# A change to a kernel

A Trainium2 kernel in raw Bass. Each change is traced through the code before it is run; then its result is given, and at the end why.

## The inputs

From the reference program:

~~~python
D_MODEL = 1024
BATCH = 1
SEQ = 512
DEPTH = 1
CONV_CH = D_MODEL // 2
CONV_WIDTH = 31
MLA_HEADS = 8
QK_NOPE = D_MODEL // 16
QK_ROPE = D_MODEL // 32
V_DIM = D_MODEL // 16
Q_LORA = 3 * D_MODEL // 8
KV_LORA = D_MODEL // 4
N_BRANCH = 2
IN_COLS = 2 * CONV_CH + Q_LORA + KV_LORA + QK_ROPE + N_BRANCH * D_MODEL
MEM_LEN = 256
X_HEADS = 4
X_HEAD_DIM = D_MODEL // 8
D_FF = 4 * D_MODEL
Q_BLOCK = 128
ROPE_THETA = 10000.0
EPS = 1e-6
CHUNK = 128
A_WIDTH = D_MODEL
A_GROUPS = 8
A_GROUP_DIM = A_WIDTH // A_GROUPS
N_HEADS = 16
HEAD_DIM = 64
B_WIDTH = N_HEADS * HEAD_DIM
DILATED_PATTERNS = ((128, 1), (512, 4), (2048, 16))
BLOCK = 128
N_BRANCHES = 2
NEG_INF = -1e30
IN_COLS_2 = 3 * A_WIDTH + 4 * B_WIDTH + N_BRANCHES * D_MODEL
_drawn_inputs = setup_inputs
def setup_inputs(seed=0):
    out = dict(first_inputs(seed))
    for name, value in second_inputs(seed + 1).items():
        if name != "x":
            out[name + "_2"] = value
    return out
def setup_inputs(seed=0):
    import zlib
    import numpy as np
    out = dict(_drawn_inputs(seed))
    spreads = {}
    factors = {'norm_mix_g': 6.6,
     'conv_b': 3.83,
     'conv_ln_g': 6.507,
     'conv_ln_b': 7.825,
     'q_norm_g': 8.0,
     'kv_norm_g': 8.0,
     'norm_xattn_g': 8.0,
     'norm_mem_g': 8.0,
     'norm_mlp_g': 8.065,
     'final_norm_g': 2.682,
     'b_s_2': 8.232,
     'g_v_2': 25.124}
    for name, (base, spread) in spreads.items():
        noise = np.random.default_rng([zlib.crc32(name.encode()), seed]).standard_normal(out[name].shape)
        drawn = base * np.exp(spread * noise) if base else spread * noise
        out[name] = __import__('jax').numpy.asarray(drawn.astype(out[name].dtype))
    for name, factor in factors.items():
        out[name] = (out[name] * factor).astype(out[name].dtype)
    return out
~~~

## The kernel

This version passes the check below. Parts that the changes do not touch are left out, as marked.

~~~python
from contextlib import ExitStack
import numpy as np
import concourse.bass as bass
from concourse import mybir
F32 = mybir.dt.float32
F32R = mybir.dt.float32r
I32 = mybir.dt.int32
ALU = mybir.AluOpType
ACT = mybir.ActivationFunctionType
AX_X = mybir.AxisListType.X
P = 128
S = 512
D = 1024
DT = D // P
QT = S // P
# ... lines 16 to 49 left out
NORMS = [("mix", 0), ("q", 3), ("kv", 2), ("conv", 4), ("mem", 0), ("xattn", 8), ("mlp", 8), ("second", 0),
         ("final", 0)]
ADDED = ["q", "kv", "conv", "xattn", "mlp"]
NORM_NO = {n: k for k, (n, _) in enumerate(NORMS)}
BROADCAST = ["q", "kv", "conv", "mlp", "second", "final"]
BC_NO = {n: k for k, n in enumerate(BROADCAST)}
# ... lines 56 to 63 left out
SPLITS = [("mix", 8, 0), ("q", 3, 1), ("kv", 2, 1), ("xattn", 8, 0), ("mlp", 8, 0), ("raw", 8, 0),
          ("second", 8, 1)]
U0, NORMED0, _t, _m = {}, {}, 0, 0
for _name, _n, _normed in SPLITS:
    U0[_name], NORMED0[_name] = _t, _m
# ... lines 69 to 97 left out
def build(nc, a, out):
    ctx = ExitStack()
    with ctx:
        def sem(name):
            return ctx.enter_context(nc.semaphore(name))
        def sb(name, shape, dt=F32, stack=ctx):
            return stack.enter_context(nc.sbuf_tensor(name, shape, dt))
# ... lines 105 to 107 left out
        sc = [bank("sc0"), bank("sc1"), bank("sc2")]
        tr = [bank("tr0"), bank("tr1")]
# ... lines 110 to 126 left out
        xtok = sb("xtok", [P, QT, D], stack=s2)
# ... lines 128 to 137 left out
        s2.enter_context(nc.sbuf_tensor("low_xul", [P, DT // 2, S], F32))
# ... lines 139 to 162 left out
        ident = sb("ident", [P, P])
        ones = sb("ones", [P, P])
        cols = sb("cols", [P, NVEC])
        both = sb("both", [P, DT])
# ... lines 167 to 178 left out
        ta, tb, tc, td, te = (sb(n, [P, S]) for n in ("ta", "tb", "tc", "td", "te"))
# ... lines 180 to 185 left out
        std, rstd = small[:, 4:8], small[:, 8:12]
# ... lines 187 to 195 left out
        oh = sb("oh", [P, 4, S], F32R, st)
        ol = sb("ol", [P, 4, S], F32R, st)
        pa = sb("pa", [P, 1280], stack=st)
        pb = sb("pb", [P, 384], stack=st)
        st.close()
        st = ExitStack()
        vrows = sb("vrows", [P, P], stack=st)
        crows = sb("crows", [TAPS, CONV], stack=st)
        st.close()
        st = ExitStack()
        xq = sb("xq", [P, XH, S], stack=st)
        xk = sb("xk", [P, XH, MEM], stack=st)
        xv = sb("xv", [P, 2, XH * XD], stack=st)
        st.close()
        ya = sb("ya", [P, PAIRS, S])
        ybh, ybl = uh, ul
        ql, kl = uh[:, PAIRS - 1, :], ul[:, PAIRS - 1, :]
        pts = sb("pts", [P, 640])
        rbc = sb("rbc", [P, S])
        nlog = sb("nlog", [P, S])
        atok = sb("atok", [P, QT, P])
        cq = gates[:, 11:16, :]
        acc, z = conv[:, 0:CT, 0:S], conv[:, 1:CT + 1, :]
        ws, bsb = ya[:, PAIRS - 1, 0:P], ya[:, PAIRS - 1, P:2 * P]
        mlp_scale = logit[:, 0:S]
        mem_work = ya[:].rearrange("p f s -> p (f s)")[:, 0:D]
        fin = ya[:].rearrange("p f s -> p (f s)").rearrange("p (q n) -> p q n", q=QT)
        out_gain, row_sq = logit[:, 0:D], small[:, 40:48]
        gate_std, gate_rstd, gate_sq = small[:, 32:36], small[:, 36:40], small[:, 40:48]
        sq_total = logit[:, 0:S]
        TOTAL = {"q": pt[:, 0:S], "kv": vtok[:].rearrange("p q d -> p (q d)")}
        conv_total = ta
        sum_h, sum_x1 = qt, kt
        AV_BANKS = ((sc[0], sc[1], sc[2], ob), (lin[0], lin[1], tr[0], tr[1]))
        AV_WORK = ((ta, tb), (te, bias))
# ... lines 231 to 237 stand in the diff
        hi_made, lo_made = sem("hi_made"), sem("lo_made")
        chunk_entered = sem("chunk_entered")
        lin_ready = sem("lin_ready")
        lin_freed = [sem("lin0_freed"), sem("lin1_freed")]
        pool_made, table_made = sem("pool_made"), sem("table_made")
        start_made = sem("start_made")
        xt_ready, xt_copied = sem("xt_ready"), sem("xt_copied")
        vec_ready, vec_copied = sem("vec_ready"), sem("vec_copied")
        trig_arg, trig_made = sem("trig_arg"), sem("trig_made")
        sq_made, sq_summed = sem("sq_made"), sem("sq_summed")
        std_made, rstd_made, diag_made, bc_ready = (sem(n) for n in ("std_made", "rstd_made", "diag_made", "bc_ready"))
        u_made, u_high, u_low = sem("u_made"), sem("u_high"), sem("u_low")
        kr_ready, kr_placed = sem("kr_ready"), sem("kr_placed")
        z_made, tap_done = sem("z_made"), sem("tap_done")
        vtr_ready, vtok_placed = sem("vtr_ready"), sem("vtok_placed")
        bias_made = sem("bias_made")
        second_scores_ready = sem("second_scores_ready")
        probs_scaled, turned_ready = sem("probs_scaled"), sem("turned_ready")
        turned_act, turned_dve = sem("turned_copied_scalar"), sem("turned_copied_vector")
        scores_ready, logits_made, probs_made = sem("scores_ready"), sem("logits_made"), sem("probs_made")
        rden_made, o_high, o_low = sem("rden_made"), sem("o_high"), sem("o_low")
        mean_ready, centred = sem("mean_ready"), sem("centred")
        y_norm, y_tanh, y_made, y_high, y_low = (sem(n) for n in ("y_norm", "y_tanh", "y_made", "y_high", "y_low"))
        m_made, m_high, m_low = sem("merged_made"), sem("merged_high"), sem("merged_low")
        mt_ready = sem("mt_ready")
        xv_ready, xv_placed = sem("xv_ready"), sem("xv_placed")
        xs_ready, xmax_made, xp_made, xrden_made, xp_scaled = (
            sem(n) for n in ("xs_ready", "xmax_made", "xp_made", "xrden_made", "xp_scaled"))
        xpt_ready, xpt_act, xpt_dve = sem("xpt_ready"), sem("xpt_copied_scalar"), sem("xpt_copied_vector")
        xo_ready, xo_high, xo_low = sem("xo_ready"), sem("xo_high"), sem("xo_low")
        f_sq, f_high, f_low = sem("f_sq"), sem("f_high"), sem("f_low")
        x1_made = sem("x1_made")
        g_square, g_poly, g_tanh = sem("gelu_square"), sem("gelu_poly"), sem("gelu_tanh")
        rbc_made = sem("rbc_made")
        values_ready, values_taken = sem("values_ready"), sem("values_taken")
# ... lines 273 to 293 left out
        gain_landed, rows_ready, rows_added, row_squared, row_base, row_gained, row_std, row_rstd = (
            sem(n) for n in ("gain_landed", "rows_ready", "rows_added", "row_squared", "row_base", "row_gained",
                             "row_std", "row_rstd"))
        vector_steps, pool_steps = sem("vector_steps"), sem("pool_steps")
        def wait(eng, s, v):
            if not isinstance(v, int) or v > 0:
                eng.wait_ge(s, v)
        def now(eng, v):
            return v if isinstance(v, int) else eng.snap(eng.to_reg(v))
        def phase(name, per_c=0, per_j=0, i=None):
            return Idx(CHUNK0[name], per_c, i), Idx(JOB0[name], per_j, i)
        def col(name, k=0):
            return cols[:, COL[name] + k:COL[name] + k + 1]
        def evacuated(eng, j):
            eng.wait_ge(lin_freed[j.slot(2)], (j + 2).half())
        def chain(eng, s):
            done = [0]
            def step(ins):
                done[0] += 1
                ins.then_inc(s, 1)
                eng.wait_ge(s, done[0])
            return step
        BC_READ = {n: (u_made, NORMED0[n] + k) for n, k in (("q", 3), ("kv", 2))}
        BC_READ.update(conv=(y_norm, CT), mlp=(mlp_scaled, 1), second=(rbc_made, 1),
                       final=(x1_made, DT))
        NTOK = {}
        WIDTH = {"q": QLORA, "kv": KVLORA, "conv": CONV}
        NTILES = dict(NORMS)
        SPLIT_TILES = {n: k for n, k, _ in SPLITS}
        SLOTS = {"mlp": (qt, kt)}
        KEYS = [P * (q + 1) for q in range(QT)]
        LOFF = [0, 128, 384, 768]
        SBANK = [(0, 0), (0, 128), (1, 0), (2, 0)]
        SCORES_AT = [1, 1, 2, 3]
        FIRST, SECOND = [tr[0], tr[0], tr[1], ob], [sc[0], sc[0], sc[1], sc[2]]
        X_BANKS = ((sc[0], sc[1]), (sc[2], ob))
# ... lines 330 to 335 stand in the diff
        FIRST_WEIGHTS = ([pa[:, 0:512], pa[:, 512:896], pa[:, 896:1152], pa[:, 1152:1280]],
                         [pt[:, 0:512], pt[:, 512:896], pb[:, 0:256], pb[:, 256:384]])
        block = ctx.enter_context(nc.Block())
        @block.sync
        def _(sp):
            def view(w):
                return w.rearrange("(k p) m -> p k m", p=P)
            def place(c, k, m):
                at = now(sp, (c + -1).v())
                if not isinstance(at, int):
                    sp.wait_ge(lo_made, 1)
                wait(sp, lo_made, at)
                return raw[:, c.slot(2), 0:k * m].rearrange("p (k m) -> p k m", k=k)
            def load(c, w, first, k, m):
                src = view(w)[:, :, bass.ds(now(sp, first), m)]
                sp.dma_start(place(c, k, m), src).then_inc(raw_landed[c.slot(2)], 16)
            def load_rope(c, w, first, rope, k):
                half = ROPE // 2
                src, second, front = (view(w)[:, :, bass.ds(now(sp, at), n)] for at, n in
                                      ((first, 96), (rope + half, half), (rope, half)))
                dst = place(c, k, P)
                sp.dma_start(dst[:, :, 0:96], src).then_inc(raw_landed[c.slot(2)], 16)
                sp.dma_start(dst[:, :, 96:96 + half], second).then_inc(swapped_landed, 16)
                sp.dma_start(dst[:, :, 96 + half:P], front).then_inc(swapped_landed, 16)
            def stream(name, w, first, k, m):
                with sp.Fori(0, COUNTS[name][0] // 4) as i:
                    c, _ = phase(name, 4, 0, i)
                    for n in range(4):
                        load(c + n, w, first + m * n + (m * 4) * i, k, m)
            w_in, w_in2 = a["w_in"][0], a["w_in_2"][0]
            for name, n in VECS:
                v = a[name] if len(a[name].shape) == 1 else a[name][0]
                sp.dma_start(vrows[COL[name]:COL[name] + n, :], v.rearrange("(n p) -> n p", p=P))\
                    .then_inc(vecs_landed, 16)
            c, _ = phase("latent")
            sp.wait_ge(x_landed[QT - 1], 16)
# ... lines 372 to 398 left out
            for m, (kind, n) in enumerate(W_ORDER):
# ... lines 400 to 419 left out
            for i in range(PAIRS):
                c = phase("pairs")[0] + 7 * i
                for m, first in enumerate((3, 4, 0, 2, 6, 7, 8)):
# ... lines 423 to 444 left out
        def _(pool):
            step = chain(pool, pool_steps)
            step(pool.memset(ident[:], 0.0))
            pool.affine_select(out=ident[:], in_=ident[:], compare_op=ALU.not_equal, fill=1.0, base=0,
# ... lines 449 to 483 left out
            with pool.Fori(0, DT) as f:
                for n, (total, part) in enumerate(((sum_h, ta), (sum_x1, tb))):
# ... lines 486 to 495 left out
        def _(pe):
# ... lines 497 to 530 left out
            def turn_tile(dst, src, n=QT, idt=ident):
                for q in range(n):
                    ins = pe.transpose(dst[:, q * P:(q + 1) * P], src(q), idt[:])
                return ins
            def sum_total(name):
                pe.wait_ge(std_made, NORM_NO[name])
                pe.wait_ge(sq_added, ADD0[name] + NTILES[name] - 1)
                for q in range(NTOK.get(name, S) // P):
                    ins = pe.matmul(tr[1][:, q:q + 1], TOTAL.get(name, sq_total)[:, q * P:(q + 1) * P], ones[:, 0:1],
                                    start=q == 0, stop=True, skip_group_check=True)
                ins.then_inc(sq_summed, 1)
            def broadcast(name):
# ... lines 543 to 547 left out
                pe.matmul(tr[0][:, 0:n], ones[:], te[:, 0:n], start=True, stop=True).then_inc(bc_ready, 1)
            def sum_added(*totals):
                for k, total in enumerate(totals):
                    for q in range(QT):
                        ins = pe.matmul(tr[1][:, 4 * k + q:4 * k + q + 1], total[:, q * P:(q + 1) * P], ones[:, 0:1],
                                        start=(k == 0 and q == 0), stop=True, skip_group_check=True)
                ins.then_inc(added_summed, 1)
            def scores(n):
                wait(pe, logits_made, n.times(4, 1))
                for q in range(QT):
                    b, o = SBANK[q]
                    ins = pe.matmul(sc[b][:, o:o + KEYS[q]], qt[:, q * P:(q + 1) * P], kt[:, 0:KEYS[q]],
                                    start=True, stop=True)
                    if q:
                        ins.then_inc(scores_ready, 1)
            def scores_of_two(n0):
                wait(pe, logits_made, n0.times(4, 1))
                for q in range(QT):
                    o, n, tok = SBANK[q][1], KEYS[q], slice(q * P, (q + 1) * P)
                    for t, (queries, keys) in enumerate(((qh, kh), (ql, kh), (qh, kl))):
                        for banks, rows, ready in ((FIRST, slice(0, 64), scores_ready),
                                                   (SECOND, slice(64, P), second_scores_ready)):
                            ins = pe.matmul(banks[q][:, o:o + n], queries[rows, tok], keys[rows, 0:n],
                                            start=t == 0, stop=t == 2)
                            if q and t == 2:
                                ins.then_inc(ready, 1)
            def turn_rows(n, banks, rows):
                for q in rows:
                    wait(pe, probs_scaled, n.times(4, q + 1))
                    for kb in range(q + 1):
                        b, o = banks[kb]
                        ins = pe.transpose(b[:, o + (q - kb) * P:o + (q - kb + 1) * P],
                                           logit[:, LOFF[q] + kb * P:LOFF[q] + (kb + 1) * P], ident[:])
                if QT - 1 in rows:
                    ins.then_inc(turned_ready, 1)
            def weigh_both(n1, weights, placed=None):
                wait(pe, turned_act, n1.times(1, 1))
                if placed is not None:
                    wait(pe, turned_dve, placed)
                for kb in range(QT):
                    for p in range(2):
                        rows = slice(64 * p, 64 * p + 64)
                        ins = pe.matmul(ob[rows, kb * P:S], vtok[:, kb, rows], weights[p][kb], start=kb == 0,
                                        stop=kb == QT - 1)
                ins.then_inc(ob_ready, 1)
            pe.wait_ge(pool_made, 1)
            pe.wait_ge(start_made, 1)
            def turn_normed(q, f):
# ... lines 596 to 607 stand in the diff
                    pe.transpose(tr[0][:, 0:NVEC], vrows[0:NVEC, :], ident[0:NVEC, 0:NVEC]).then_inc(vec_ready, 1)
                pe.wait_ge(x_landed[q], 16)
                pe.wait_ge(xn_made, q + 1)
                for f in range(DT - 2):
                    ins = turn_normed(q, f)
                    if q == QT - 1:
                        ins.then_inc(xt_ready, 1)
            turn_late(DT - 2)
            c, j = phase("latent")
            for m in range(6):
                if m == 0:
# ... lines 619 to 639 stand in the diff
            pe.wait_ge(xt_copied, DT)
            c, j = phase("conv")
            for m in range(8):
                job(c + m, j + m, DT, uh, ul)
                if m == 0:
                    evacuated(pe, Idx(JOB0["latent"] + 5))
                    pe.wait_ge(start_made, SEL_MADE)
                    pe.matmul(sc[0][:], sel[64:128, :], logit[64:128, 0:S], start=True, stop=True).then_inc(kr_ready, 1)
                if m == 1:
                    broadcast("kv")
            pe.wait_ge(u_low, U0["kv"] + 2)
            pe.wait_ge(kr_placed, 1)
            def head(c, j, n, p):
                job(c, j, 3, cqh, cql)
                job(c + 1, j + 1, 2, ckh, ckl)
                def score():
                    placed = now(pe, n.times(1, 1))
                    evacuated(pe, j)
                    pe.wait_ge(keys_placed, placed)
                    if p:
                        wait(pe, turned_act, n.times(1, 0))
                    scores(n)
                def turn_values():
                    evacuated(pe, j + 1)
                    turn_tile(tr[0], lambda kb: td[:, kb * P:(kb + 1) * P]).then_inc(vtr_ready, 1)
                def turn_first():
                    wait(pe, vtok_placed, n.times(1, 1))
                    turn_rows(n, TURNED[1], (0, 1, 2))
                between = {1: turn_first, 3: lambda: turn_rows(n, TURNED[1], (3,))}
                if p:
                    between[7] = lambda: weigh_both(n, FIRST_WEIGHTS)
                job(c + 2, j + 2, DT, uh, ul, between={2: score, 5: turn_values})
                job(c + 3, j + 3, DT, uh, ul, between=between)
            with pe.Fori(0, HEADS // 2) as i:
                c, j = phase("heads", 8, 8, i)
                head(c, j, Idx(0, 2, i), 0)
                head(c + 4, j + 4, Idx(1, 2, i), 1)
            def sum_conv():
                pe.wait_ge(conv_added, CT - 1)
                pe.wait_ge(turned_act, HEADS)
                pe.matmul(sc[0][:], ones[:], conv_total[:], start=True, stop=True).then_inc(mean_ready, 1)
# ... lines 681 to 689 left out
            def turn_memory(f):
# ... lines 691 to 693 left out
                turn_tile(sc[f % 3], lambda q: memtok[:, q, f * P:(f + 1) * P], 2).then_inc(mt_ready, 1)
            c, j = phase("w_out")
            for m, (kind, n) in enumerate(W_ORDER):
# ... lines 697 to 711 left out
            def x_turn(hd):
                for b in range(2):
                    pe.wait_ge(xp_scaled, 2 * hd + b + 1)
                    wait(pe, (xpt_act, xpt_dve)[b], hd)
                    for q in range(2):
                        for kb in range(2):
                            ins = pe.transpose(tr[b][:, kb * 256 + q * P:kb * 256 + (q + 1) * P],
                                               xp[:, hd % 2, 2 * b + q, kb * P:(kb + 1) * P], ident[:])
# ... lines 720 to 728 left out
            job(c, j, DT, xuh, xul, before=tiles_of(u_low, U0["xattn"]))
# ... lines 730 to 761 left out
            for m in range(4):
                job(c + m, j + m, DT, uh, ul, before=tiles_of(u_low, U0["mlp"]) if m == 0 else None)
# ... lines 764 to 785 left out
            def token_products(c, m, q, ready):
                bank = AV_BANKS[m // 4][q]
                slot, tok = (c + m).slot(4), slice(q * P, (q + 1) * P)
                for k in range(2):
                    f, at = 2 * (m % 4) + k, slice(512 * k, 512 * k + 512)
                    if ready is values_ready and m < 4 and q == 0:
                        pe.wait_ge(u_low, U0["raw"] + f + 1)
# ... lines 793 to 834 left out
            def pair(c, j, g):
# ... lines 836 to 841 left out
                def turn_mixing():
                    pe.wait_ge(ws_masked, g + 1)
                    pe.wait_ge(turned_act, HEADS + 2 * g + 1)
                    pe.transpose(tr[0][:, 0:P], ws, ident[:]).then_inc(wst_ready, 1)
                def mix():
# ... lines 847 to 849 left out
                    for q in range(QT):
                        ins = pe.matmul(tr[1][:, q * P:(q + 1) * P], atok[:, q, :], wst[:],
                                        start=True, stop=True)
                    ins.then_inc(mix_ready, 1)
                job(c, j, DT, vh, vl, before=tiles_of(u_low, U0["second"]) if g == 0 else None)
# ... lines 855 to 861 left out
                job(c + 6, j + 6, DT, vh, vl, between={0: mix, 3: lambda: weigh_pair(g)})
# ... lines 863 to 868 left out
            def turn_residual(f):
# ... lines 870 to 872 left out
                turn_tile(tr[f % 2], lambda q: h[:, f, q * P:(q + 1) * P]).then_inc(fin_ready, 1)
# ... lines 874 to 883 left out
            def token_rows(m, q):
                bank = ((sc[0], sc[1], sc[2], ob), (lin[0], lin[1], tr[0], tr[1]))[m // 4][q]
# ... lines 886 to 910 left out
        def _(act):
            for q in range(QT):
                act.dma_start(xtok[:, q, :], a["x"][0][q * P:(q + 1) * P, :]).then_inc(x_landed[q], 16)
# ... lines 914 to 916 left out
            def split(c):
# ... lines 918 to 926 left out
                act.activation(wh[:, c.slot(4), 0:size], raw[:, c.slot(2), 0:size], ACT.Copy).then_inc(hi_made, 1)
# ... lines 928 to 941 left out
                act.activation(dst, src[:, 0:n], ACT.Square).then_inc(sq_made, 1)
            def norm_std(name):
                if NTILES[name]:
                    act.wait_ge(sq_summed, SUMMED[name])
                wait(act, rstd_made, NORM_NO[name])
                n = NTOK.get(name, S) // P
                act.activation(std[:, 0:n], tr[1][:, 0:n], ACT.Sqrt, bias=eps,
                               scale=1.0 / WIDTH.get(name, D)).then_inc(std_made, 1)
            def norm_high(name, dst):
                for f in range(SPLIT_TILES[name]):
                    u = U0[name] + f
                    act.wait_ge(u_made, NORMED0[name] + f + 1)
                    act.activation(dst[:, f, :], (tc, td)[u % 2][:], ACT.Copy).then_inc(u_high, 1)
            def gain_high(dst, src, gain):
                act.activation(dst, src, ACT.Identity, scale=gain).then_inc(u_high, 1)
            def exps(n):
                for q in range(QT):
                    wait(act, logits_made, n.times(4, q + 1 + 1))
                    p = logit[:, LOFF[q]:LOFF[q] + KEYS[q]]
                    act.activation(p, p, ACT.Exp, bias=nmax[:, q:q + 1], scale=-1.0, accum_out=den[:, q:q + 1])\
                        .then_inc(probs_made, 1)
            def o_split(f, at):
                wait(act, ob_ready, f.times(1, 1))
                act.activation(oh[:, at, :], ob[:], ACT.Copy).then_inc(o_high, 1)
            def copy_first_keys(n, p):
                wait(act, turned_ready, n.times(1, 1))
                act.activation(WEIGHTS[p][0], TURNED[p][0][0][:], ACT.Copy).then_inc(turned_act, 1)
            act.wait_ge(start_made, 2)
            act.activation(small[:, 2:3], eps, ACT.Sqrt)
            def x_deviation(q):
                act.wait_ge(xsq_made, q + 1)
                act.activation(std[:, q:q + 1], x_sq[:, q:q + 1], ACT.Sqrt, bias=eps, scale=1.0 / D)\
                    .then_inc(x_std if q < QT - 1 else std_made, 1)
            for q in range(QT):
                act.wait_ge(x_landed[q], 16)
# ... lines 977 to 988 stand in the diff
                if m < 5:
# ... lines 990 to 999 stand in the diff
                    act.activation(trig[64:128, :], kt[64:128, :], ACT.Sin).then_inc(trig_made, 1)
            norm_high("q", cqh)
            norm_std("kv")
            c, j = phase("conv")
            for m in range(8):
                split(c + (m + 2))
                if m % 2 == 0:
                    to(j + m, z[:, m // 2, PAD:PAD + S], ACT.Copy, scale=0.5)
                else:
                    wait(act, z_made, m // 2 - 1)
                    to(j + m, (logit[:, 512:1024], pt[:, 0:512])[(m // 2) % 2], ACT.Tanh, scale=0.5)
                if m == 2:
                    norm_high("kv", ckh)
            def head(c, j, n, p, g):
                split(c + 3)
                act.activation(kt[0:64, :], read(j + 1)[0:64, :], ACT.Copy).then_inc(keys_placed, 1)
                to(j + 1, td[:], ACT.Copy)
                split(c + 4)
                exps(n)
                wait(act, rden_made, n.times(1, 1))
                for q in range(QT):
                    at = logit[:, LOFF[q]:LOFF[q] + KEYS[q]]
                    act.activation(at, at, ACT.Copy, scale=rden[:, q:q + 1]).then_inc(probs_scaled, 1)
                wait(act, vtr_ready, n.times(1, 1))
                act.activation(vtok[:, :, VD * p:VD * p + VD], tr[0][:].rearrange("p (q d) -> p q d", q=QT)[:, :, NOPE:P],
                               ACT.Copy).then_inc(vtok_placed, 1)
                to(j + 2, gates[:, g, :], ACT.Tanh, scale=0.5)
                split(c + 5)
                wait(act, turned_ready, n.times(1, 1))
                act.activation(FIRST_WEIGHTS[p][0], sc[0][:], ACT.Copy)
                act.activation(FIRST_WEIGHTS[p][1], sc[1][:, 0:384], ACT.Copy)
                act.activation((pa[:, 896:1280], pb[:])[p], sc[2][:, 0:384], ACT.Copy).then_inc(turned_act, 1)
                split(c + 6)
            def two_heads(c, j, n, f, at):
                head(c, j, n, 0, 4 * at)
# ... lines 1035 to 1051 left out
            for t in range(CT + 1):
# ... lines 1053 to 1057 left out
                if t:
                    act.wait_ge(y_made, t)
                    act.activation(yh[:, t - 1, :], (tc, td)[(t - 1) % 2][:], ACT.Copy).then_inc(y_high, 1)
# ... lines 1061 to 1063 left out
            for m in range(4):
# ... lines 1065 to 1071 left out
                if m == 2:
                    act.wait_ge(memsq_made, 2)
                    act.wait_ge(rstd_made, NORM_NO["mem"])
                    act.activation(std[:, 0:2], mem_sq, ACT.Sqrt, bias=eps, scale=1.0 / D).then_inc(std_made, 1)
                if m == 3:
                    act.wait_ge(rstd_made, NORM_NO["mem"] + 1)
                    for q in range(2):
                        act.activation(memtok[:, q, :], memtok[:, q, :], ACT.Copy, scale=mem_rstd[:, q:q + 1])\
                            .then_inc(mem_scaled, 1)
                for f in (2 * m, 2 * m + 1):
                    act.wait_ge(m_made, f + 1)
                    act.activation(uh[:, f, :], (tc, td)[f % 2][:], ACT.Copy).then_inc(m_high, 1)
            c, j = phase("w_out")
            for m, (kind, n) in enumerate(W_ORDER):
# ... lines 1086 to 1091 left out
                for f in MEM_TURNS.get(m, {}).values():
                    act.wait_ge(mt_ready, f + 1)
                    act.activation(memh[:, f, :], sc[f % 3][:, 0:MEM], ACT.Identity, scale=col("norm_mem_g", f))\
                        .then_inc(mem_high, 1)
                if kind == "k":
                    to(j + m, xk[:, n, :], ACT.Copy, n=MEM)
# ... lines 1098 to 1104 left out
            def x_copied(hd):
                act.wait_ge(xpt_ready, 2 * hd + 1)
                act.activation(X_TURNED[hd][:, :, 0:256], tr[0][:].rearrange("p (k q) -> p k q", k=2), ACT.Copy)\
                    .then_inc(xpt_act, 1)
            def x_high(hd):
                act.wait_ge(xo_ready, hd + 1)
                act.activation(xoh[:, hd, :], X_OUT[hd][:], ACT.Copy).then_inc(xo_high, 1)
            c, j = phase("xq")
            for m in range(XH):
# ... lines 1114 to 1121 left out
                to(j + m, xq[:, m, :], ACT.Copy, scale=CROSS_Q_SCALE)
# ... lines 1123 to 1128 left out
            act.activation(xv[:, 0, :], lin[0][:], ACT.Copy).then_inc(xv_placed, 1)
# ... lines 1130 to 1140 left out
            def up(half, trip):
                c, j = phase(f"up{half}", 4, 4, trip)
                f = Idx(16 * half, 4, trip)
                for m in range(4):
# ... lines 1145 to 1147 left out
                    act.activation(fh[:, 4 * trip + m, :], (tc, td)[m % 2][:], ACT.Copy).then_inc(f_high, 1)
# ... lines 1149 to 1176 left out
            def av_take(n, q):
                k = 4 * n + q
                act.wait_ge(av_ready, k + 1)
                act.activation(av_slot(n, q), AV_BANKS[n][q][:].rearrange("p (g d) -> p g d", g=4), ACT.Copy,
# ... lines 1181 to 1195 left out
            def normed_high(*tiles):
                for f in tiles:
                    act.wait_ge(u_made, NORMED0["second"] + f + 1)
                    act.activation(vh[:, f, :], (tc, td)[(U0["second"] + f) % 2][:], ACT.Copy).then_inc(u_high, 1)
            def value_take(n, q):
                act.wait_ge(values_ready, 4 * n + q + 1)
                act.activation(gb[:, 4 * n:4 * n + 4, q * P:(q + 1) * P],
                               AV_BANKS[n][q][:].rearrange("p (g d) -> p g d", g=4), ACT.Copy,
# ... lines 1204 to 1210 left out
            act.activation(std[:], final_sq[:], ACT.Sqrt, bias=eps).then_inc(std_made, 1)
# ... lines 1212 to 1248 left out
            for i in range(PAIRS):
# ... lines 1250 to 1252 left out
                act.activation(qh[:], read(j)[:], ACT.Copy, scale=DILATED_Q_SCALE).then_inc(qk_high, 1)
                split(c + 3)
                act.activation(kh[:], read(j + 1)[:], ACT.Copy).then_inc(qk_high, 1)
# ... lines 1256 to 1269 left out
                act.activation(wst[:], tr[0][:, 0:P], ACT.Copy).then_inc(wst_placed, 1)
# ... lines 1271 to 1275 left out
                act.activation(ybh[:, i, :], tc[:], ACT.Copy).then_inc(yb_high, 1)
# ... lines 1277 to 1280 left out
            for m in range(DT):
# ... lines 1282 to 1284 left out
                act.activation(vh[:, m, :], ya[:, m, :], ACT.Copy).then_inc(ya_high, 1)
            c, _ = phase("proj_a")
            act.wait_ge(ya_low, DT)
            for m in range(DT):
                split(c + (m + 2))
                act.wait_ge(m_made, DT + m + 1)
                act.activation(uh[:, m, :], (tc, td)[m % 2][:], ACT.Copy).then_inc(m_high, 1)
                act.wait_ge(fin_ready, m + 1)
                act.activation(fin[:, :, m * P:(m + 1) * P], tr[m % 2][:].rearrange("p (q n) -> p q n", q=QT), ACT.Copy)\
# ... lines 1294 to 1306 left out
            for q in range(QT):
                row_squares(1, q)
                act.wait_ge(row_squared, QT + q + 1)
                act.activation(std[:, q:q + 1], row_sq[:, QT + q:QT + q + 1], ACT.Sqrt, bias=row_sq[:, q:q + 1],
# ... lines 1311 to 1313 left out
                act.activation(fin[:, q, 0:512], fin[:, q, 0:512], ACT.Copy, scale=rstd[:, q:q + 1])\
                    .then_inc(fin_scaled_scalar, 1)
        @block.vector
        def _(dve):
# ... lines 1318 to 1333 left out
            def norm_rstd(name, dst=rstd):
                k, n = NORM_NO[name], NTOK.get(name, S) // P
                dve.wait_ge(std_made, k + 1)
                dve.reciprocal(dst[:, 0:n], std[:, 0:n]).then_inc(rstd_made, 1)
                dve.wait_ge(rstd_made, k + 1)
            def diagonal(name, r_, squared=False):
                for q in range(NTOK.get(name, S) // P):
                    at = r_[:, q:q + 1]
                    ins = dve.tensor_scalar(te[:, q * P:(q + 1) * P], ident[:], at, at if squared else None, ALU.mult,
# ... lines 1343 to 1347 left out
            def norm_apply(name, gain, src, hi, lo):
                n = SPLIT_TILES[name]
                dve.wait_ge(bc_ready, BC_NO[name] + 1)
                for f in range(n + 1):
                    u = U0[name] + f
                    if f < n:
                        wait(dve, u_low, u - 1)
                        dve.scalar_tensor_tensor((tc, td)[u % 2][:], src(f), col(gain, f), tr[0][:], ALU.mult, ALU.mult)\
                            .then_inc(u_made, 1)
                    if f:
                        dve.wait_ge(u_made, NORMED0[name] + f)
                        low(lo[:, f - 1, :], (tc, td)[(u - 1) % 2][:], hi[:, f - 1, :], u_high, u, u_low)
            def gain_low(dst, src, gain, high, k):
                dve.wait_ge(u_high, k)
                dve.scalar_tensor_tensor(dst, src, gain, high.bitcast(F32), ALU.mult, ALU.subtract).then_inc(u_low, 1)
# ... lines 1363 to 1371 left out
            for k, s_ in enumerate((logits_made, mix_read, yb_low, ya_made,
                                    hsq_added)):
                dve.memset(small[:, 64 + k:65 + k], 0.0).then_inc(s_, 1)
            dve.memset(ones[:], 1.0).then_inc(start_made, 1)
# ... lines 1376 to 1382 left out
            for o in (64, 96):
                dve.tensor_tensor(sel[64:128, o:o + 32], ident[64:128, 64:96], ident[64:128, 96:128], ALU.add)\
                    .then_inc(start_made, 1)
            def x_normed(q):
                if q < QT - 1:
                    dve.wait_ge(x_std, q + 1)
                    dve.reciprocal(rstd[:, q:q + 1], std[:, q:q + 1]).then_inc(x_rstd, 1)
                    dve.wait_ge(x_rstd, q + 1)
                else:
                    dve.wait_ge(std_made, 1)
                    dve.reciprocal(rstd[:, q:q + 1], std[:, q:q + 1]).then_inc(rstd_made, 1)
                    dve.wait_ge(rstd_made, 1)
                dve.wait_ge(x_landed[q], 16)
                dve.tensor_scalar(xn[:, q, :], xtok[:, q, :], rstd[:, q:q + 1], None, ALU.mult).then_inc(xn_made, 1)
# ... lines 1397 to 1399 left out
            x_normed(3)
            dve.wait_ge(vec_ready, 1)
            dve.tensor_copy(cols[:], tr[0][:, 0:NVEC]).then_inc(vec_copied, 1)
            dve.wait_ge(vec_copied, 1)
            lower(Idx(0))
            for f in range(DT):
                dve.wait_ge(xt_ready, f + 1)
                gain_low(ul[:, f, :], XN_BANKS[f][:], col("norm_mix_g", f), uh[:, f, :], f + 1)
            lower(Idx(1))
            step(dve.tensor_tensor(both[:], cols[:, COL["final_norm_g"]:COL["final_norm_g"] + DT],
                                   cols[:, COL["g_norm_2"]:COL["g_norm_2"] + DT], ALU.mult))
            step(dve.tensor_scalar(hb, cols[:, COL["conv_ln_b"]:COL["conv_ln_b"] + CT], 0.5, None, ALU.mult))
            def rope_arguments():
                r = slice(64, 128)
                dve.wait_ge(consts_landed, 16)
                dve.wait_ge(pos_landed, 16)
                ang, tmp = kt[r, :], logit[r, 0:S]
                freq, c_a, c_b, c_c = (consts[r, k:k + 1] for k in range(4))
                step(dve.tensor_copy(tmp, qt[r, :].bitcast(I32)))
                step(dve.tensor_scalar(ang, tmp, freq, None, ALU.mult))
                step(dve.tensor_scalar(tmp, ang, float(np.float32(1 / (2 * np.pi))), ROUND, ALU.mult, ALU.add))
                step(dve.tensor_scalar(tmp, tmp, -ROUND, None, ALU.add))
                for part in TWO_PI:
                    step(dve.scalar_tensor_tensor(ang, tmp, -part, ang, ALU.mult, ALU.add))
                step(dve.tensor_scalar(ang, ang, 3.141592, -3.141592, ALU.min, ALU.max))
                step(dve.scalar_tensor_tensor(tmp, ang, -1.0, ang, ALU.mult, ALU.max))
                step(dve.tensor_scalar(tmp, tmp, c_b, c_c, ALU.mult, ALU.add))
                dve.scalar_tensor_tensor(ang, ang, c_a, tmp, ALU.mult, ALU.add).then_inc(trig_arg, 1)
            c, j = phase("latent")
            for m in range(6):
                lower(c + (m + 2))
                if m == 1:
                    rope_arguments()
                if m == 0:
                    dve.wait_ge(vec_ready, 2)
# ... lines 1435 to 1440 stand in the diff
                evacuated(dve, j + m)
            norm_apply("q", "q_norm_g", lambda f: cq[:, f, :], cqh, cql)
            dve.wait_ge(trig_made, 1)
            freed(dve.tensor_tensor(logit[:, 0:S], read(j + 5)[:], trig[:], ALU.mult), j + 5)
            c, j = phase("conv")
            lower(c + 2)
            dve.wait_ge(kr_ready, 1)
            dve.tensor_copy(kt[64:128, :], sc[0][64:128, :]).then_inc(kr_placed, 1)
            norm_diag("kv")
            for m in range(1, 8):
                if m == 2:
                    for k in (3, 4):
                        evacuated(dve, Idx(JOB0["latent"] + k))
                    norm_apply("kv", "kv_norm_g", lambda f: cq[:, 3 + f, :], ckh, ckl)
                lower(c + (m + 2))
                if m % 2:
                    t = m // 2
                    evacuated(dve, j + (m - 1))
                    evacuated(dve, j + m)
                    th = (logit[:, 512:1024], pt[:, 0:512])[t % 2]
                    zt = z[:, t, PAD:PAD + S]
                    dve.scalar_tensor_tensor(zt, th, 1.0, zt, ALU.add, ALU.mult).then_inc(z_made, 1)
            dve.wait_ge(z_made, CT)
            dve.wait_ge(pool_made, 2)
            def head(c, j, n, p, run):
                freed(dve.scalar_tensor_tensor(qt[:], read(j)[:], LINEAR_Q_SCALE, trig[:], ALU.mult, ALU.mult), j)
                lower(c + 3)
                run(0)
                maxima(n)
                run(1)
                wait(dve, probs_made, n.times(4, 4))
                dve.reciprocal(rden, den).then_inc(rden_made, 1)
                lower(c + 4)
                run(2)
                lower(c + 5)
                run(3)
                lower(c + 6)
            def two_heads(c, j, t, n):
                def tap(w):
                    zt, at = z[:, t, w % TAPS:w % TAPS + S], (acc[:, t, :], te[:])[w % 2]
# ... lines 1481 to 1490 left out
                    else:
                        ins = dve.tensor_tensor(acc[:, t, :], acc[:, t, :], te[:], ALU.add)
# ... lines 1493 to 1509 left out
            for t in range(CT):
                dve.scalar_tensor_tensor(acc[:, t, :], sc[0][:], -1.0 / CONV, acc[:, t, :], ALU.mult, ALU.add)\
# ... lines 1512 to 1520 left out
            for t in range(CT):
                dve.scalar_tensor_tensor(acc[:, t, :], acc[:, t, :], col("conv_ln_g", t), tr[0][:], ALU.mult, ALU.mult)\
# ... lines 1523 to 1555 left out
            for m in range(4):
# ... lines 1557 to 1559 left out
                if m == 2:
                    dve.wait_ge(std_made, NORM_NO["mem"] + 1)
                    dve.reciprocal(mem_rstd, std[:, 0:2]).then_inc(rstd_made, 1)
            merge_low(DT - 1, 0)
            c, j = phase("w_out")
            for m, (kind, n) in enumerate(W_ORDER):
                lower(c + (m + 2))
                if m and W_ORDER[m - 1][0] == "w":
                    f = W_ORDER[m - 1][1]
                    evacuated(dve, j + (m - 1))
                    gain_low(xul[:, f, :], h[:, f, :], col("norm_xattn_g", f), xuh[:, f, :], U0["xattn"] + f + 1)
                for f in MEM_TURNS.get(m, {}).values():
                    dve.wait_ge(mem_high, f + 1)
                    dve.scalar_tensor_tensor(meml[:, f, :], sc[f % 3][:, 0:MEM], col("norm_mem_g", f),
# ... lines 1574 to 1594 left out
            def x_copied(hd):
                dve.wait_ge(xpt_ready, 2 * hd + 2)
                dve.tensor_copy(X_TURNED[hd][:, :, 256:512], tr[1][:].rearrange("p (k q) -> p k q", k=2))\
# ... lines 1598 to 1626 left out
            def mlp_low(f):
                evacuated(dve, j + f)
                gain_low(ul[:, f, :], h[:, f, :], col("norm_mlp_g", f), uh[:, f, :], U0["mlp"] + f + 1)
# ... lines 1630 to 1650 left out
            for half in range(2):
                with dve.Fori(1 - half, 4) as i:
                    up(half, i)
                if half == 0:
                    dve.wait_ge(bc_ready, BC_NO["mlp"] + 1)
                    dve.tensor_copy(mlp_scale, tr[0][:]).then_inc(mlp_scaled, 1)
                    dve.wait_ge(mlp_scaled, 1)
                with dve.Fori(0, 4) as i:
                    c, j = phase(f"down{half}", 4, 2, i)
                    for m in range(2):
# ... lines 1661 to 1667 left out
                        if half == 1:
                            dve.wait_ge(u_high, f.times(1, U0["raw"] + 1))
                            dve.scalar_tensor_tensor(ul[:, f.v(), :], at, both[:, bass.ds(f.v(), 1)],
                                                     uh[:, f.v(), :].bitcast(F32), ALU.mult, ALU.subtract)\
                                .then_inc(u_low, 1)
# ... lines 1673 to 1693 left out
            step(dve.reciprocal(final_rstd, std))
            step(dve.scalar_tensor_tensor(final_sq, tr[1][:, 4:8], 1.0 / D, final_rstd, ALU.mult, ALU.mult))
# ... lines 1696 to 1702 left out
            dve.tensor_copy(rbc[:], tr[0][:]).then_inc(rbc_made, 1)
# ... lines 1704 to 1709 left out
            def normed_input(f):
                u = U0["second"] + f
                wait(dve, u_low, u - 1)
                dve.scalar_tensor_tensor((tc, td)[u % 2][:], h[:, f, :], both[:, f:f + 1], rbc[:], ALU.mult, ALU.mult)\
                    .then_inc(u_made, 1)
            def normed_low(f):
                u = U0["second"] + f
                dve.wait_ge(u_made, NORMED0["second"] + f + 1)
                low(vl[:, f, :], (tc, td)[u % 2][:], vh[:, f, :], u_high, u + 1, u_low)
# ... lines 1719 to 1786 left out
            def copy_other_keys(n, p):
                wait(dve, turned_ready, n.times(1, 1))
                if p == 0:
                    dve.tensor_copy(kt[:], tr[1][:])
                    dve.tensor_copy(pts[:, 0:256], ob[:, 0:256]).then_inc(turned_dve, 1)
                else:
                    dve.tensor_copy(pt[:, 512:896], sc[1][:, 0:384])
                    dve.tensor_copy(pts[:, 256:640], sc[2][:, 0:384]).then_inc(turned_dve, 1)
            for i in range(PAIRS):
# ... lines 1796 to 1814 left out
                freed(dve.scalar_tensor_tensor(te[:], ta[:], 1.0, read(j + 3)[:], ALU.add, ALU.mult), j + 3)
                evacuated(dve, j + 3)
                evacuated(dve, j + 2)
                dve.scalar_tensor_tensor(tb[:], tb[:], 0.25, te[:], ALU.mult, ALU.mult).then_inc(gate_prod, 1)
# ... lines 1819 to 1824 left out
                freed(dve.scalar_tensor_tensor(te[:], ta[:], 1.0, read(j + 4)[:], ALU.add, ALU.mult), j + 4)
# ... lines 1826 to 1829 left out
                dve.scalar_tensor_tensor(tc[:], ob[:], 0.5, te[:], ALU.mult, ALU.mult).then_inc(yb_made, 1)
                dve.wait_ge(mix_ready, g.times(1, 1))
                dve.scalar_tensor_tensor(ta[:].rearrange("p (q t) -> p q t", q=QT),
                                         tr[1][:].rearrange("p (q t) -> p q t", q=QT),
# ... lines 1834 to 1843 left out
            for m in range(DT):
# ... lines 1845 to 1850 left out
                dve.scalar_tensor_tensor(h[:, m, :], h[:, m, :], col("final_norm_g", m), tr[0][:], ALU.mult,
# ... lines 1852 to 1859 left out
            def add_rows(n, q):
                bank = ((sc[0], sc[1], sc[2], ob), (lin[0], lin[1], tr[0], tr[1]))[n][q]
# ... lines 1862 to 1878 left out
            for q in range(QT):
                add_rows(1, q)
                dve.wait_ge(row_std, q + 1)
                dve.reciprocal(rstd[:, q:q + 1], std[:, q:q + 1]).then_inc(row_rstd, 1)
# ... lines 1883 to 1912 left out
~~~

## The check

Each version is built for the chip and then run in the instruction-level simulator with its race detector on. The run must end, and the outputs must be finite and agree with the reference within bounds. A version can fail by a data race, a semaphore race, a deadlock, NaN or inf, wrong values, a read of memory that it has not written, or a refusal by the build. The simulator fills memory that was never written with NaN and refuses most reads of bytes that still belong to an earlier tile. The race detector takes semaphore waits and drains, with what follows from them, as order. Queue order serves between TensorE's matmuls and transposes, except in the row-tile case below; on another engine it does not order a compute instruction's write after an earlier compute instruction's read, whatever the distance. It also counts as data races, when nothing orders them, two engines on one PSUM bank and 32-partition quadrant, reads included; two matmuls from different row tiles of one tiling mode into one bank and quadrant; and two Pool instructions in which different Q7 cores both read or both write the same 16 partitions, the cores being counted from each operand's start partition. A wait on an engine's compute instruction covers its earlier compute instructions. Most reads of SBUF or PSUM bytes last written under another tensor's name are refused, padding included.

## Change 1, to the kernel above

~~~diff
--- before.py
+++ after.py
@@ -231,7 +231,9 @@
         mem_landed, vecs_landed, taps_landed, consts_landed, pos_landed = (
             sem(n + "_landed") for n in ("mem", "vecs", "taps", "consts", "pos"))
         x_landed = [sem(f"x{q}_landed") for q in range(QT)]
-        xsq_made, x_turned = sem("xsq_made"), sem("x_turned")
+        xsq_made = sem("xsq_made")
+        deviations_placed, deviations_spread, h_restored = (
+            sem(n) for n in ("deviations_placed", "deviations_spread", "h_restored"))
         x_std, x_rstd, xn_made = sem("x_std"), sem("x_rstd"), sem("xn_made")
         raw_landed = [sem("raw0_landed"), sem("raw1_landed")]
         swapped_landed, gating_landed = sem("swapped_landed"), sem("gating_landed")
@@ -330,6 +332,8 @@
         X_OUT = (sc[0], sc[1], sc[2], ob)
         X_TURNED = [xpt[:, 0, :, :], xpt[:, 1, :, :], late_xpt[:, 0, :, :], late_xpt[:, 1, :, :]]
         XN_BANKS = [sc[0], sc[1], sc[2], ob, tr[1], lin[1], tr[0], sc[0]]
+        H_ORDER = (0, 5, 4, 6, 1, 2, 3, 7)
+        H_COPIED = {f: k + 1 for k, f in enumerate(H_ORDER)}
         TURNED = ([(tr[0], 0), (tr[1], 0), (ob, 0), (tr[1], 384)], [(sc[0], 0), (sc[1], 0), (sc[2], 0), (sc[2], 256)])
         WEIGHTS = ([qt[:, 0:512], kt[:, 0:384], pts[:, 0:256], kt[:, 384:512]],
                    [pt[:, 0:512], pt[:, 512:896], pts[:, 256:512], pts[:, 512:640]])
@@ -596,12 +600,11 @@
                 return pe.transpose(XN_BANKS[f][:, q * P:(q + 1) * P], xn[:, q, f * P:(f + 1) * P], ident[:])
             def turn_late(f):
                 pe.wait_ge(*((vec_copied, 1) if f == DT - 2 else (u_low, 1)))
+                if f == DT - 1:
+                    pe.wait_ge(xt_copied, H_COPIED[0])
                 for q in range(QT):
                     ins = turn_normed(q, f)
                 ins.then_inc(xt_ready, 1)
-            def turn_bare(f):
-                pe.wait_ge(*((u_low, DT) if f < 3 else (xt_copied, f - 2)))
-                turn_tile(sc[f % 3], lambda q: xtok[:, q, f * P:(f + 1) * P]).then_inc(x_turned, 1)
             for q in range(QT):
                 if q == QT - 1:
                     pe.wait_ge(vecs_landed, 16 * len(VECS))
@@ -619,21 +622,26 @@
                     job(c, j, DT, uh, ul, before=tiles_of(u_low, U0["mix"]),
                         between={2: lambda: turn_late(DT - 1)})
                 else:
+                    if m == 1:
+                        pe.wait_ge(xt_copied, H_COPIED[5])
                     job(c + m, j + m, DT, uh, ul)
-                if m < 4:
-                    turn_bare(2 * m)
-                    turn_bare(2 * m + 1)
                 if m == 0:
                     pe.wait_ge(taps_landed, 16)
+                    pe.wait_ge(u_low, 5)
+                    pe.wait_ge(xt_copied, H_COPIED[4])
                     for t in range(CT):
                         ins = pe.transpose(tr[1][:, t * 32:t * 32 + TAPS], crows[:, t * P:(t + 1) * P],
                                            ident[0:TAPS, 0:TAPS])
                     ins.then_inc(vec_ready, 1)
                 if m == 1:
                     pe.wait_ge(vec_copied, 2)
+                    pe.wait_ge(deviations_placed, 1)
+                    pe.wait_ge(xt_copied, H_COPIED[6])
+                    pe.matmul(tr[0][:], ones[:], te[:], start=True, stop=True).then_inc(deviations_spread, 1)
                 if m == 3:
                     sum_total("q")
                 if m == 4:
+                    pe.wait_ge(h_restored, DT)
                     broadcast("q")
                 if m == 5:
                     sum_total("kv")
@@ -977,12 +985,19 @@
                 wait(act, xsq_made, q)
                 act.activation(logit[:, 0:D], xtok[:, q, :], ACT.Square, accum_out=x_sq[:, q:q + 1]).then_inc(xsq_made, 1)
                 x_deviation(q)
+            def keep_normed(f):
+                act.wait_ge(u_low, U0["mix"] + f + 1)
+                act.activation(h[:, f, :], XN_BANKS[f][:], ACT.Copy).then_inc(xt_copied, 1)
             split(Idx(0))
             act.wait_ge(vec_copied, 1)
             for f in range(DT):
                 act.wait_ge(xt_ready, f + 1)
                 gain_high(uh[:, f, :], XN_BANKS[f][:], col("norm_mix_g", f))
+                if f == 2:
+                    keep_normed(0)
             split(Idx(1))
+            for f in H_ORDER[1:4]:
+                keep_normed(f)
             c, j = phase("latent")
             for m in range(6):
                 split(c + (m + 2))
@@ -990,10 +1005,9 @@
                     name, f = ("q", m) if m < 3 else ("kv", m - 3)
                     square(name, f, read(j + m))
                     to(j + m, cq[:, m, :], ACT.Copy)
-                if m < 4:
-                    for f in (2 * m, 2 * m + 1):
-                        act.wait_ge(x_turned, f + 1)
-                        act.activation(h[:, f, :], sc[f % 3][:], ACT.Copy).then_inc(xt_copied, 1)
+                if m < 2:
+                    for f in H_ORDER[4 + 2 * m:6 + 2 * m]:
+                        keep_normed(f)
                 if m == 3:
                     norm_std("q")
                     act.wait_ge(trig_arg, 1)
@@ -1435,6 +1449,14 @@
                     dve.tensor_copy(taps[:].rearrange("p (t w) -> p t w", t=CT),
                                     tr[1][:, 0:CT * 32].rearrange("p (t w) -> p t w", t=CT)[:, :, 0:TAPS])\
                         .then_inc(vec_copied, 1)
+                    for q in range(QT):
+                        ins = dve.tensor_scalar(te[:, q * P:(q + 1) * P], ident[:], std[:, q:q + 1], None, ALU.mult)
+                    ins.then_inc(deviations_placed, 1)
+                if m == 2:
+                    dve.wait_ge(deviations_spread, 1)
+                    dve.wait_ge(xt_copied, DT)
+                    for f in range(DT):
+                        dve.tensor_tensor(h[:, f, :], h[:, f, :], tr[0][:], ALU.mult).then_inc(h_restored, 1)
                 if m == 3:
                     norm_diag("q")
             for m in range(3):
~~~

### Trace

1. Hunks in order.
 - Semaphores: `x_turned` goes; `deviations_placed`, `deviations_spread`, `h_restored` come.
 - Constants: `H_ORDER = (0, 5, 4, 6, 1, 2, 3, 7)`, so `H_COPIED` is 0:1, 5:2, 4:3, 6:4, 1:5, 2:6, 3:7, 7:8.
 - PE setup: `turn_late(7)` gains a wait on `xt_copied` 1; `turn_bare` (xtok into sc banks) goes.
 - PE latent loop: waits before job 1 and before the tap transposes, a matmul of `ones` and `te` into `tr[0]`, and a wait on `h_restored` 8 before `broadcast("q")`.
 - ACT setup: `keep_normed(f)` copies `XN_BANKS[f]` into `h[:, f, :]`; order 0, then 5, 4, 6.
 - ACT latent loop: copies of tiles 1, 2 at m=0 and 3, 7 at m=1.
 - DVE: `te` gets diag(std) at m=0; at m=2 `h` is multiplied by `tr[0]`.

2. Arithmetic. `xn[:, q, :]` is `xtok` times `rstd`, and `rstd` is the reciprocal of `std`. The bank holds xn transposed, with no gain, because the gain enters in `gain_high` and `gain_low` on the way out. Column q*128+t of `te` holds std[t, q] on partition t only. The product `ones.T @ te` gives std[t, q] on every partition at column q*128+t. `h[:, f, q*128+t]` is xn[t, q, f] there, so the product restores x up to a few fp32 roundings, about 1e-7 relative. Both matmul operands are fp32, not split. Column order and scale agree.

3. Bank sc0, tiles 0 and 7. Can `turn_late(7)` overwrite tile 0 too early? Readers of tile 0 are ACT `gain_high(0)`, DVE `gain_low(0)` (u_low 1) and ACT `keep_normed(0)`, which waits `u_low` 1 (U0["mix"] is 0) and increments `xt_copied` to 1. PE waits `u_low` 1 and `xt_copied` 1. All three are covered, and the two engines' reads of the bank are themselves ordered: `gain_low` waits `u_high`, and the copy waits `u_low`.

4. Does that wait close a cycle? `keep_normed(0)` sits after `gain_high` of f=2, which needs `xt_ready` 3. The first six tiles are turned before job 0. `turn_late(7)` is at `between` 2, inside job 0. Whether it runs before or after tile 2, job 0 needs at most `u_low` 3 by then, supplied by DVE from `xt_ready` 3 and `u_high` 3. ACT reaches `xt_copied` 1 without tile 7. After that, f=3 to 6 proceed, `xt_ready` 8 arrives, and `u_low` reaches 8. No cycle.

5. lin[1], tile 5. Job 1 writes lin[1]. Before it, PE waits `xt_copied` 2, the copy of tile 5, which waited `u_low` 6. Tile 5's gain reads precede that. Job 0 goes to the other lin bank, which is in no `XN_BANKS` entry. The wait covers every reader.

6. tr[1], tile 4. The tap transposes wait `u_low` 5 and `xt_copied` 3. The third increment is tile 4 (0, 5, 4). DVE reads the taps after `vec_ready` 2. Later `sum_total("q")` writes tr[1] after PE has waited `vec_copied` 2 at m=1. Ordered.

7. tr[0], tile 6. The spreading matmul waits `xt_copied` 4, which is tile 6, itself behind `u_low` 7. The earlier vector copy from tr[0] is behind `vec_copied` 1. `start=True` over all 512 columns overwrites, so no stale sum enters. The next writer is `broadcast("q")` at m=4, after `h_restored` 8, that is, all eight DVE reads. Between them PE writes lin banks and tr[1] only. No collision on tr[0] shows.

8. sc1, sc2, ob and sc0 for tiles 1, 2, 3, 7. With `turn_bare` gone, nothing rewrites them in the latent phase. The next printed write is the `sc[0]` matmul in conv, behind the kept `pe.wait_ge(xt_copied, DT)`, which now means all eight copies. Tile 7 is the last copied, waiting on `u_low` 8.

9. Buffer `te`. DVE writes it at m=0; four disjoint slices, and the last increments `deviations_placed`. The page on PSUM and engine queues in the Trainium skill has VectorE as a strict FIFO, and the check says a wait on a compute instruction covers its engine's earlier compute instructions. PE waits `deviations_placed` 1. `norm_diag("q")` rewrites `te` at m=3, after DVE waited `deviations_spread` 1 at m=2, so the PE read is over. Earlier users of `te` in left-out lines cannot be judged.

10. `std` read for `te`. Who wrote it? ACT `x_deviation`, ending in `x_std` 3 and `std_made` 1, both waited for in `x_normed`. Does `norm_std("q")` overwrite it too soon? It waits `sq_summed`, from `sum_total("q")` at PE m=3, and PE waited `deviations_placed` at m=1. So the write follows the read through PE.

11. Buffer `h`. ACT writes all eight tiles; DVE waits `xt_copied` 8 before the first multiply, so the cross-engine read is ordered. Each op is in place on one tile, with one SBUF input and one PSUM input. The VectorE limit of one PSUM tensor input from the skill's PSUM page is kept. Does any later reader need `h_restored`? PE waits for 8 before `broadcast("q")`, and `bc_ready` carries it onward to DVE and everything after, long before w_out uses `h`.

12. Does the early write of `h[:, 0, :]` hit something live? The old copies began after `u_low` 8, when `xn` was dead; the new one runs while `turn_late(6)` and `turn_late(7)` may still read `xn`. The old code also read `xtok` by PE while `h` was being written, so `h` and `xtok` are disjoint. The declarations of `h` and `xn` are left out; no printed line overlaps them.

13. Progress, middle and last trips. ACT after the gain loop: split(1), copies 5, 4, 6 need `u_low` 7 only; DVE makes that from `u_high`. ACT m=0: split(2), read job 0, copies 1, 2. DVE m=0: lower(2), taps, `te`. PE m=1: `xt_copied` 2, job 1, then `vec_copied` 2, `deviations_placed` 1, `xt_copied` 4. ACT m=1 reads job 1 and copies 3, 7, giving 8. DVE m=2: lower(4) wants split(4), at ACT m=2; then the spread and 8. PE m=2 and m=3 do not wait on DVE's multiply; ACT `norm_std("q")` waits `sq_summed` from PE m=3. PE m=4 waits `h_restored` 8, which DVE gives at m=2. Each wait points backwards.

14. Removed block. `x_turned` had its increments in `turn_bare` and its wait in the ACT loop; both go. Under the other waits on `xt_copied` at 8, ACT squares, DVE `xn` writes and PE reads of `xn` are all behind `u_low` 8, so reuse of `xtok` space stays ordered. Semaphores grow by two net; the total cannot be formed.

15. Weighing. No printed line gives a fault. The riskiest access is `turn_late(7)` writing sc0 over tile 0 while it is still being copied; `pe.wait_ge(xt_copied, H_COPIED[0])` closes it. For tr[0], the `h_restored` wait does. What remains is the unseen placement of `h` against `xn` and unseen uses of `te`. The forecast is a pass.

Verdict before the run: it passes the check (chance of passing: 82 in 100).

### Result

The version passed the check. It also gave the right result on a Trainium2 chip.

## Why change 1 passed

A near version failed with a data race:

~~~text
PsumBankConflict: PSUM bank conflict (core 0): DVE READ(sc0) and the earlier Activation READ(sc0) both use PSUM bank 2, partitions 0-31, and nothing orders them: the earlier instruction is Activation instruction #18 and engine DVE is only synchronized with Activation instructions through #16.
Prior Instruction I-6578 : ACT Activation out=[dt.float32@h_set:[[4096, 128], [1, 512]]] in=[dt.float32@sc0_set:[[512, 128], [1, 512]], 0, 1, 0] func=ActivationFunctionType.Copy  update:S[xt_copied]++1
[cut]
~~~

From that version to this one:

~~~diff
--- before.py
+++ after.py
@@ -987,4 +987,5 @@
                 x_deviation(q)
             def keep_normed(f):
+                act.wait_ge(u_low, U0["mix"] + f + 1)
                 act.activation(h[:, f, :], XN_BANKS[f][:], ACT.Copy).then_inc(xt_copied, 1)
             split(Idx(0))
@@ -993,5 +994,5 @@
                 act.wait_ge(xt_ready, f + 1)
                 gain_high(uh[:, f, :], XN_BANKS[f][:], col("norm_mix_g", f))
-                if f == 1:
+                if f == 2:
                     keep_normed(0)
             split(Idx(1))
~~~

The easiest break was bank `sc0`, which holds tile 0. ACT now reads it twice: `gain_high(uh[:, 0, :], ...)` and then the copy into `h`. DVE reads it once, in `gain_low`. Of ACT's two reads, the DVE read waits only for the first, through `u_high` 1, so nothing on DVE's side orders it against the later ACT copy. `act.wait_ge(u_low, U0["mix"] + f + 1)` in `keep_normed` makes the copy follow `gain_low` of the same tile.

The near version lacks that line. Its message names `DVE READ(sc0)` against ACT instruction #18, whose printed form writes `h_set` and updates `xt_copied`. DVE was synchronised only through #16, likely `gain_high` of tile 0. The deciding rule comes from the check and the message, and the Trainium skill's PSUM page agrees: two engines on one bank and quadrant collide even when both read.

In the passing version, `pe.wait_ge(xt_copied, H_COPIED[0])` then keeps tile 7 off the bank. Waits for counts 2, 3 and 4 protect `lin[1]`, `tr[1]` and `tr[0]`. `pe.wait_ge(h_restored, DT)` holds `broadcast("q")` back from `tr[0]` until all eight multiplies are done. The column order of diag(std) matches the transposed tiles, so the product restores x. The passing version also gave the right result on the chip.

The trace in hindsight. The forecast was right. Step 3 decided it: "`gain_low` waits `u_high`, and the copy waits `u_low`" is the order that the near version lacked. Step 12 is false where it says the new write "runs while `turn_late(6)` and `turn_late(7)` may still read `xn`". `turn_late(7)` waits for `xt_copied` 1, the end of the tile 0 copy, and the other seven copies follow the gain loop, hence `xt_ready` 8. Of the two, only `turn_late(6)` could overlap, and only with the tile 0 copy; so could the last turns of tiles 3 to 5, because that copy needs only `xt_ready` 3. Steps 9 and 12 rested on left-out lines for `te` and for the placement of `h` and `xn`; the pass settles both under the checker. Step 15 ranks the tile 7 overwrite as riskiest, while the run shows the ACT and DVE reads of `sc0`, which step 3 had closed.

To carry over. When a change adds a second read of a PSUM bank on one engine while another engine also reads that bank, check that a semaphore orders the new read against the other engine's read, not just against the write and the next overwrite.
